# A change to a kernel

A Trainium2 kernel in Tile. Each change is traced through the code before it is run; then its result is given, and at the end why.

## The inputs

From the reference program:

~~~python
D_MODEL = 1024
BATCH = 1
SEQ = 2048
DEPTH = 1
CHUNK = 64
POOL_WIDTH = D_MODEL // 2
POOL_GROUPS = 4
POOL_GROUP_DIM = POOL_WIDTH // POOL_GROUPS
POOL_WINDOWS = (2, 4, 8, 16)
CONV_WIDTH = D_MODEL // 2
CONV_K = 31
D_FF = 4 * D_MODEL
IN_COLS = POOL_WIDTH + 2 * CONV_WIDTH + 2 * D_MODEL
EPS = 1e-6
kernel_name = "hybrid_pool_conformer_conv_gated_block"
_drawn_inputs = setup_inputs
def setup_inputs(seed: int = 0) -> dict:
    key = jax.random.key(seed)
    ks = jax.random.split(key, 20)
    L, D = DEPTH, D_MODEL
    nrm = lambda k, shape, fan_in: jax.random.normal(k, shape, jnp.float32) * (fan_in ** -0.5)
    gain = lambda k, shape: 1.0 + 0.05 * jax.random.normal(k, shape, jnp.float32)
    return {
        "x": jax.random.normal(ks[0], (BATCH, SEQ, D), jnp.float32),
        "norm_mix_pre": gain(ks[1], (L, D)),
        "w_in": nrm(ks[2], (L, D, IN_COLS), D),
        "pool_w": nrm(ks[3], (L, POOL_GROUPS, POOL_GROUP_DIM, POOL_GROUP_DIM), POOL_GROUP_DIM),
        "pool_scale": gain(ks[4], (L, POOL_WIDTH)),
        "w_pool_out": nrm(ks[5], (L, POOL_WIDTH, D), POOL_WIDTH),
        "conv_w": nrm(ks[6], (L, CONV_K, CONV_WIDTH), CONV_K),
        "conv_b": 0.02 * jax.random.normal(ks[7], (L, CONV_WIDTH), jnp.float32),
        "conv_ln_g": gain(ks[8], (L, CONV_WIDTH)),
        "conv_ln_b": 0.02 * jax.random.normal(ks[9], (L, CONV_WIDTH), jnp.float32),
        "w_conv_out": nrm(ks[10], (L, CONV_WIDTH, D), CONV_WIDTH),
        "w_o": nrm(ks[11], (L, D, D), D),
        "norm_mix_post": gain(ks[12], (L, D)),
        "norm_mlp_pre": gain(ks[13], (L, D)),
        "w_up": nrm(ks[14], (L, D, D_FF), D),
        "w_down": nrm(ks[15], (L, D_FF, D), D_FF),
        "norm_mlp_post": gain(ks[16], (L, D)),
    }
def setup_inputs(seed=0):
    import zlib
    import numpy as np
    out = dict(_drawn_inputs(seed))
    spreads = {}
    factors = {'conv_b': 3.583, 'conv_ln_b': 6.818}
    for name, (base, spread) in spreads.items():
        noise = np.random.default_rng([zlib.crc32(name.encode()), seed]).standard_normal(out[name].shape)
        drawn = base * np.exp(spread * noise) if base else spread * noise
        out[name] = __import__('jax').numpy.asarray(drawn.astype(out[name].dtype))
    for name, factor in factors.items():
        out[name] = (out[name] * factor).astype(out[name].dtype)
    return out
~~~

## The kernel

This version passes the check below. Parts that the changes do not touch are left out, as marked.

~~~python
from contextlib import ExitStack, contextmanager
import concourse.bass as bass
import concourse.tile as tile
from concourse import mybir
from concourse._compat import with_exitstack
from concourse.masks import make_identity
F32 = mybir.dt.float32
F32R = mybir.dt.float32r
I32 = mybir.dt.int32
AF = mybir.ActivationFunctionType
ALU = mybir.AluOpType
NOSYNC = mybir.DependencyInfo(mybir.DependencyClass.NoSync, mybir.DependencyReason.SCHED_ONLY)
P = 128
D = 1024
SEQ = 2048
T = 512
TB = 1024
NB = SEQ // TB
DC = D // P
CPS = DC // 2
CW = 512
CC = CW // P
TAPS = 31
DFF = 4096
SLABS = DFF // D
WINDOWS = (2, 4, 8, 16)
HALO = 16
EPS = 1e-6
AHEAD = 260
URGENT = 1500
SQ = 2.0**-24
MAGIC = float(0x5F3759DF)
C_PRE = 0
C_PSC = 8
C_CB = 12
C_LG = 16
C_LB = 20
C_POST = 24
C_MPRE = 32
C_MPOST = 40
C_CNT = 48
C_CW = C_CNT + 4 * HALO
# ... lines 43 to 49 stand in the diff
def block_kernel(
    ctx: ExitStack,
    tc: tile.TileContext,
    xt: bass.AP,
    w_in: bass.AP,
# ... lines 55 to 62 left out
):
    nc = tc.nc
    def pool(name, bufs, stack=ctx, **kw):
        return stack.enter_context(tc.tile_pool(name=name, bufs=bufs, **kw))
    PS = dict(space=bass.MemoryType.PSUM)
    p_const = pool("const", 1)
    p_dram = pool("dram", 1, space=bass.MemoryType.DRAM)
    p_sm = pool("psm", 4)
    p_wr = pool("pwr", 5)
# ... lines 72 to 75 left out
    ps_rb = pool("psrb", 2, **PS)
# ... lines 77 to 80 left out
    def mk(pl, tag, dt=F32, shape=(P, TB)):
        return pl.tile(list(shape), dt, tag=tag, name=nm(tag))
    def dram(tag, shape=(P, TB), dt=F32):
        return p_dram.tile(list(shape), dt, tag=nm(tag), name=nm(tag))
    def two(ap):
        return ap.rearrange("p (c t) -> p c t", c=2)
    def per_token(ap):
        return ap.unsqueeze(1).to_broadcast([P, 2, T])
    def add(o, a, b):
        return nc.vector.tensor_tensor(o, a, b, op=ALU.add)
    def sub(o, a, b):
        return nc.vector.tensor_tensor(o, a, b, op=ALU.subtract)
    def mul(o, a, b):
# ... lines 94 to 99 stand in the diff
        return i
    @contextmanager
    def behind():
        traced = nc.cur_bb.bb.instructions
        last, at = traced[-1], dict(marks)
        yield
        start = next(k for k in reversed(range(len(traced))) if traced[k] is last) + 1
        for i in traced[start:]:
            to = at.get(i.engine, at.get(mybir.EngineType.PE))
            if to is not None:
                tc.add_manual_dep(i, to.name, NOSYNC, reason="background")
    cst = p_const.tile([P, NCONST], F32, tag="cst", name="cst")
# ... lines 112 to 115 left out
    inv_d = p_const.tile([P, 1], F32, tag="invd", name="inv_d")
    nc.gpsimd.memset(inv_d, 1.0 / D)
    inv_c = p_const.tile([P, 1], F32, tag="invc", name="inv_c")
# ... lines 119 to 123 left out
    vd = [dram("vd", (P, TAPS - 1 + SEQ)) for _ in range(CC)]
    ud = [dram("ud", (P, HALO + SEQ)) for _ in range(CC)]
# ... lines 126 to 129 left out
    sad, sbd, mad, x1d = (
# ... lines 131 to 133 left out
    yd, zd, mxd = (
        {(b, c, p): dram(tag, dt=dt) for b in range(NB) for c in range(CC) for p in parts}
        for tag, dt, parts in (("yd", F32, (0,)), ("zd", F32, (0, 1)), ("mxd", F32, (0, 1)))
    )
    fd, lod = {}, {}
    def col(i):
        return cst[:, i : i + 1]
    def split(src, pl, tag):
        hi = mk(pl, tag, F32R)
        lo = mk(pl, tag, F32R)
# ... lines 144 to 160 stand in the diff
        with tc.high_priority(offset=ahead[0]):
            raw = mk(p_wr, "wr")
            load(raw[:, :n], src)
            return split_w(raw, n)
    def passes(n):
# ... lines 166 to 168 left out
    def matmuls(ps, w, at, rhs, start=True, stop=True):
        order = passes(len(rhs))
        for n, (wp, k, xp) in enumerate(order):
            i = nc.tensor.matmul(
                ps,
                w[wp][:, (at + k) * P : (at + k + 1) * P],
                rhs[k][xp],
                start=start and n == 0,
                stop=stop and n == len(order) - 1,
                skip_group_check=True,
            )
        return i
    def psum(lab):
        return ps_mm.tile([P, TB], F32, tag="mm", name=nm(lab))
    def cell_rhs(cells):
        return [
            tuple(part[:, c * T : (c + 1) * T] for part in cell) for cell in cells for c in (0, 1)
        ]
    def product(ps, w, cells, start=True, stop=True):
# ... lines 188 to 195 stand in the diff
                load(raw[q], src[q])
            return raw[q]
        def minus(a, b, op=sub):
            o = mk(p_ws, "ws")
# ... lines 200 to 205 stand in the diff
                s[1] = minus(get(2), get(3), add)
                s[2] = minus(s[1], get(0))
# ... lines 208 to 220 stand in the diff
            sub(o, a, b)
# ... lines 222 to 228 stand in the diff
                ops[i].append(split(x, pl, tag))
                yield
        t1, t2 = [], []
        ops[6] = []
        for j in J:
# ... lines 234 to 237 left out
        ops[4] = []
        for j in J:
            ops[4].append(split(minus(raw(2 + j, 0), t2[j]), pl, tag))
            yield
        for i, cells in ((3, [raw(*c) for c in B[3]]), (5, t1)):
            ops[i] = []
# ... lines 244 to 292 stand in the diff
        else:
            t = sm("s1")
            mul(t, st, q)
            t2 = sm("s2")
            mul(t2, t, q)
# ... lines 298 to 303 left out
        for _ in range(3):
            t = sm("s1")
            mul(t, y, y)
            t2 = sm("s2")
# ... lines 308 to 310 left out
            y = y2
        if q is not None:
            y2 = sm("sy")
            mul(y2, y, q)
# ... lines 315 to 321 stand in the diff
        dg = mk(*tmp, F32R)
        for i, part in enumerate((yh, yl)):
            nc.vector.tensor_tensor(
                dg[:, i * T : (i + 1) * T].rearrange("p (g q) -> p g q", g=G),
                ident.unsqueeze(1).to_broadcast([P, G, P]),
                f32(part).unsqueeze(2).to_broadcast([P, G, P]),
                op=ALU.mult,
            )
        return dg
    def spread_pe(dg, w=None):
        rb = mk(ps_rb, "rb", F32, (P, T))
        for i in (0, 1):
            nc.tensor.matmul(
                rb, ones if w is None else w, dg[:, i * T : (i + 1) * T],
# ... lines 336 to 352 stand in the diff
        def add(self, src, scale=1.0):
            sq = mk(*self.tmp)
            nc.scalar.activation(sq, src, AF.Square, scale=scale)
            if self.ss is None:
                self.ss = sq
            else:
                add(self.ss, self.ss, sq)
        def total(self):
            o = self.ss[:, :T]
            add(o, o, self.ss[:, T:])
            return o
# ... lines 364 to 367 left out
    p_ss = pool("pss", 1, early)
    p_v = pool("pv", 2, early)
    BIG, TR = (p_big, "big"), (p_tr, "tr")
    W = HALO + TB
    def tr(dt=F32):
# ... lines 373 to 379 stand in the diff
            nc.scalar.activation(dst[:, s], src[:, s], AF.Copy, scale=col(gain + 2 * c + i))
    def lazily(make):
        kept = {}
        def get(c, t):
            if (c, t) not in kept:
# ... lines 385 to 430 stand in the diff
            mul(two(x[c, t]), two(x[c, t]), per_token(r[:, t * T : (t + 1) * T]))
            return x[c, t]
        yield from token_parts(ops, lazily(make), *BIG, TR)
    def block_out(a, b):
        if b is None:
            return a
# ... lines 437 to 444 stand in the diff
                if m == 0:
                    sg[t] = g if s is not None else tr()
                    mark(nc.scalar.activation(sg[t], g, AF.Sigmoid))
                else:
                    sg[t, 1] = g
                if t in sg and (t, 1) in sg:
                    o = sg[t]
                    mul(o, o, sg[t, 1])
# ... lines 453 to 460 stand in the diff
                o = tr()
                mark(nc.scalar.copy(o, ps))
# ... lines 463 to 484 stand in the diff
            for k in range(TAPS):
                wk = col(C_CW + c * TAPS + k)
                if k == 0:
                    nc.vector.tensor_scalar(
                        acc, v[:, :TB], wk, col(C_CB + c), op0=ALU.mult, op1=ALU.add
                    )
                else:
# ... lines 492 to 510 stand in the diff
            y[c] = window()
            load(y[c], yd[b, c, 0])
        for t in (0, 1):
            s = slice(t * T, (t + 1) * T)
            rb = mk(ps_rb, "rb", F32, (P, T))
            nc.tensor.matmul(rb, mean_c, sh[:, s], start=True, stop=False)
            nc.tensor.matmul(rb, mean_c, sl[:, s], start=False, stop=True)
            nc.scalar.copy(mu[:, s], rb)
# ... lines 519 to 565 stand in the diff
                add(s2[:, lo:], s[:, lo:], s[:, lo - m : W - m])
                s, m = s2, 2 * m
                yield
            if b == 0:
                mul(
                    s[:, HALO : HALO + w],
                    s[:, HALO : HALO + w],
                    cst[:, C_CNT + g * HALO : C_CNT + g * HALO + w],
                )
# ... lines 575 to 589 stand in the diff
                lo, ps, col(C_PSC + g), f32(hi), op0=ALU.mult, op1=ALU.subtract
            )
            yield
            load(mxd[b, g, 0], f32(hi))
            load(mxd[b, g, 1], f32(lo))
            yield
    def fetch(d, b):
        cells = []
        for c in range(CC):
            hl = mk(*BIG, F32R), mk(*BIG, F32R)
# ... lines 600 to 606 left out
        nxt = fetch_one(keys[0])
# ... lines 608 to 612 left out
    def branch_a(b, mixed, bg):
        def gate_of(k):
            sg = tr()
            load(sg, sad[(b, *k)])
            return sg
        keys = [(c, t) for c in range(CPS) for t in (0, 1)]
        for (c, t), sg in ahead_by_one(keys, gate_of):
            if t == 0:
                w = load_w(w_po[c])
            ps = psum("A")
            for q in (0, 1):
                mark(matmuls(ps[:, q * T : (q + 1) * T], w, CC * q, half(mixed, t)))
            with tc.high_priority(offset=URGENT):
                mark(mul(sg, ps, sg))
            load(mad[b, c, t], sg)
            bg()
    def merge(b, bg):
        z = fetch(zd, b)
        merged = {}
        def gate_of(k):
            sg, ma = tr(), tr()
# ... lines 634 to 636 left out
        keys = [(c, t) for c in range(CPS) for t in (1, 0)]
        for (c, t), (sg, ma) in ahead_by_one(keys, gate_of):
            if t == 1:
                w = load_w(w_co[c])
            ps = psum("B")
# ... lines 642 to 644 left out
            add(sg, sg, ma)
            merged[c, t] = split(sg, *BIG)
            bg()
        return merged
# ... lines 649 to 654 stand in the diff
                ws = [load_w(w_o[2 * c + i]) for i in (0, 1)]
                for t in ts:
                    ps = psum("wo")
                    for i in (0, 1):
                        i_mm = matmuls(
                            ps[:, i * T : (i + 1) * T], ws[i], 0,
                            cell_rhs([merged[k, t] for k in range(CPS)]),
                        )
                    mark(i_mm)
                    o[c, t] = mk(*BIG)
# ... lines 665 to 704 stand in the diff
                if s is not None:
                    mark(add(o, ps, s))
                    ps = o
# ... lines 708 to 718 stand in the diff
                    keep("t3", d)
# ... lines 720 to 807 stand in the diff
            got = [fo()]
            load(got[0], w_down[2 * LAST + o, {5: 2, 6: 0, 1: 0, 3: 1, 7: 0, 4: 3, 2: 1}[i]])
            if i in (5, 7):
                got.append(fo())
# ... lines 812 to 814 left out
        keys = [(o, i) for o in (0, 1) for i in DOWN]
        for (o, i), got in ahead_by_one(keys, fetch_one):
# ... lines 817 to 820 left out
            if i == 7:
                sub(t, t, got[1])
            if i == 6:
                sub(t, s, t)
# ... lines 825 to 841 stand in the diff
        def get(o, q):
            t = mk(p_wr, "wr")
            load(t, raw(o, q))
            return t
        def source(i, o):
# ... lines 847 to 858 left out
            if i == 7:
                t = mk(p_ws, "ws")
                sub(t, get(o, 0), get(o, 2))
                return t
            return get(o, {1: 0, 2: 1, 4: 3}[i])
        def part(i, o):
# ... lines 865 to 873 stand in the diff
                nc.scalar.copy(hi, t)
                load(f32(lo), lows[i, o])
                return hi, lo
        return part
    def token_cells(s, i, b):
        a, m = {
# ... lines 880 to 882 left out
            6: ("t2", None),
            4: ((1, 0), "t2"),
            5: ((0, 1), (0, 0)),
            3: ((1, 1), None),
# ... lines 887 to 892 stand in the diff
                u = 2 * s + j
                t = tr()
                load(t, fd[b, u, a])
# ... lines 896 to 902 stand in the diff
                cells.append((hi, lo))
        return cells
    def down_product(s, i, b, w, cells, bg=None):
        for o in (0, 1):
            ps = psum("down")
# ... lines 908 to 916 left out
    class Finish:
        def __init__(self, b, t):
            self.b, self.t, self.sq, self.x = b, t, Squares(TR), {}
        def cell(self, c, y):
            self.sq.add(y, SQ)
            gained(y, y, C_MPOST, c)
            self.x[c] = y
        def fetch(self, c):
            x = mk(*BIG)
            load(x, x1d[self.b, c, self.t])
# ... lines 927 to 933 stand in the diff
            self.rb = spread_pe(dg)
            yield 1
        def finish(self, c):
            x, y = self.x.pop(c)
# ... lines 938 to 940 left out
    def finish_steps(b, t, y):
# ... lines 942 to 945 left out
        f.ss = f.sq.total()
        yield from f.root()
        for c in y:
            f.fetch(c)
            yield 1
# ... lines 951 to 959 stand in the diff
        if s == LAST or b == 0:
            w = [part(i, o) for o in (0, 1)]
        cells = nxt
        if n + 1 < len(jobs):
            nxt = token_cells(*jobs[n + 1])
# ... lines 965 to 975 left out
        def bg():
            with behind():
                for g in list(left):
                    if next(g, None) is None:
                        left.remove(g)
# ... lines 981 to 996 left out
    for g in left:
        drain(g)
# ... lines 999 to 1002 left out
    fin.ss = fin.sq.total()
    drain(fin.root())
    for c in (2, 3, 0, 1):
        fin.finish(c)
def kernel(**inputs):
# ... lines 1008 to 1028 left out
    params = np.concatenate(
        [
            cols(g["norm_mix_pre"]),
            cols(g["pool_scale"]),
            cols(g["conv_b"]),
            cols(g["conv_ln_g"]),
# ... lines 1035 to 1057 left out
    args = [nc.dram_tensor(k, a.shape, F32, kind="ExternalInput").ap() for k, a in arrays.items()]
    args.append(nc.dram_tensor("out", (NB, CPS, 2, P, TB), F32, kind="ExternalOutput").ap())
# ... lines 1060 to 1064 left out
~~~

## The check

Each version is built for the chip and then run in the instruction-level simulator with its race detector on. The run must end, and the outputs must be finite and agree with the reference within bounds. A version can fail by a data race, a semaphore race, a deadlock, NaN or inf, wrong values, a read of memory that it has not written, or a refusal by the build. The simulator fills memory that was never written with NaN and refuses most reads of bytes that still belong to an earlier tile. Tile gives a tile its slot at its first write; tiles of one tag take their slots in the order in which the code first writes them, while other ready work may be reordered; a deadlock over slots is found when the kernel is built.

## Change 1, to the kernel above

~~~diff
--- before.py
+++ after.py
@@ -43,7 +43,7 @@
 NCONST = C_CW + CC * TAPS
 GLU, POOL, GA, GB = (((4, 2), (5, 3)), ((0, 1),), ((6, 8), (7, 9)), ((10, 12), (11, 13)))
 IN_OCTS = GLU + POOL + GA + GB
-ORDER = (7, 1, 2, 6, 4, 5, 3)
+EARLY, LATE = (1, 2), (7, 6, 4, 5, 3)
 def f32(ap):
     return ap.bitcast(F32)
 @with_exitstack
@@ -94,6 +94,8 @@
         return nc.vector.tensor_tensor(o, a, b, op=ALU.mult)
     def load(o, src):
         return nc.sync.dma_start(o, src)
+    def store(o, src):
+        return nc.scalar.dma_start(o, src)
     marks = {}
     def mark(i):
         marks[i.ins.engine] = i.ins
@@ -144,17 +146,14 @@
         nc.scalar.copy(hi, src)
         sub(lo, src, f32(hi))
         return hi, lo
-    def split_w(src, n=TB, key=None, b=0):
+    def split_w(src, n=TB, low=None):
         hi = mk(p_wh, "wh", F32R)
         lo = mk(p_wl, "wl", F32R)
         nc.scalar.copy(hi[:, :n], src[:, :n])
-        if key is not None and b:
-            load(f32(lo), lod[key])
-            return hi, lo
-        sub(lo[:, :n], src[:, :n], f32(hi[:, :n]))
-        if key is not None:
-            lod[key] = dram("lod")
-            load(lod[key], f32(lo))
+        if low is None:
+            sub(lo[:, :n], src[:, :n], f32(hi[:, :n]))
+        else:
+            load(f32(lo), low)
         return hi, lo
     ahead = [AHEAD]
     def load_w(src, n=TB):
@@ -188,8 +187,9 @@
         rhs = cell_rhs(cells)
         for q in (0, 1):
             mark(matmuls(ps[:, q * T : (q + 1) * T], w, 4 * q, rhs, start, stop))
-    def weight_parts(src, key, b):
-        raw, s = {}, {}
+    kept = {}
+    def weight_parts(src, key, b, keep, raw):
+        s, later = {}, []
         def get(q):
             if q not in raw:
                 raw[q] = mk(p_wr, "wr")
@@ -200,6 +200,12 @@
             op(o, a, b)
             return o
         def source(i):
+            if i in (1, 2, 4):
+                return get({1: 0, 2: 1, 4: 3}[i])
+            if keep and b:
+                t = mk(p_wr, "wr")
+                load(t, kept[key, i, "sum"])
+                return t
             if i == 7:
                 return minus(get(0), get(2))
             if i == 6:
@@ -208,13 +214,23 @@
                 return s[2]
             if i == 5:
                 return s[1]
-            if i == 3:
-                return minus(get(1), s[2])
-            return get({1: 0, 2: 1, 4: 3}[i])
+            return minus(get(1), s[2])
+        def save(i, what, tile):
+            kept[key, i, what] = dram("kept")
+            later.append((kept[key, i, what], f32(tile)))
         def part(i):
             with tc.high_priority(offset=ahead[0]):
-                return split_w(source(i), key=(key, i), b=b)
-        return part
+                t = source(i)
+                w = split_w(t, low=kept[key, i, "low"] if keep and b else None)
+            if keep and not b:
+                save(i, "low", w[1])
+                if i not in (1, 2, 4):
+                    save(i, "sum", t)
+            return w
+        def flush():
+            while later:
+                load(*later.pop())
+        return part, flush
     def token_parts(ops, raw, pl, tag, tmp):
         def minus(a, b):
             o = mk(*tmp)
@@ -222,7 +238,7 @@
             return o
         J = (0, 1)
         B = [(0, 0), (1, 0)], [(0, 1), (1, 1)], [(2, 0), (3, 0)], [(2, 1), (3, 1)]
-        for i, cells in ((7, None), (1, B[0]), (2, B[2])):
+        for i, cells in ((1, B[0]), (2, B[2]), (7, None)):
             ops[i] = []
             for j in J:
                 x = minus(raw(2 + j, 1), raw(j, 1)) if cells is None else raw(*cells[j])
@@ -244,49 +260,80 @@
             for j in J:
                 ops[i].append(split(cells[j], pl, tag))
                 yield
-    def octet(src, key, b, ops, sink, tmp, lab, bg):
-        def held(ps):
-            s = mk(*tmp)
+    class Parts:
+        def __init__(self, gen):
+            self.ops = {}
+            self.gen = gen(self.ops)
+        def step(self):
+            next(self.gen, None)
+        def need(self, i):
+            while len(self.ops.get(i, ())) < 2:
+                next(self.gen)
+            return self.ops[i]
+    class Octet:
+        def __init__(self, src, u, b, parts, sink, lab, keep=False, raw=None):
+            self.parts, self.sink, self.lab = parts, sink, lab
+            self.raw = raw or {}
+            self.weight, self.flush = weight_parts(src[u], (lab, u), b, keep, self.raw)
+            self.ps = {}
+        def held(self, ps):
+            s = tr()
             mark(nc.scalar.copy(s, ps))
             return s
-        part = weight_parts(src[key], (lab, key), b)
-        y = psum(lab)
-        product(y, part(7), ops[7], stop=False)
-        s7 = held(y)
-        bg()
-        x = psum(lab)
-        product(x, part(1), ops[1], stop=False)
-        s1 = held(x)
-        bg()
-        z = psum(lab)
-        product(z, part(2), ops[2])
-        sink(0, 0, z, s1)
-        bg()
-        product(x, part(6), ops[6], start=False, stop=False)
-        s2 = held(x)
-        bg()
-        product(y, part(4), ops[4], start=False)
-        sink(1, 0, y, s2)
-        bg()
-        product(x, part(5), ops[5], start=False, stop=False)
-        sink(1, 1, x, s7)
-        bg()
-        product(x, part(3), ops[3], start=False)
-        sink(0, 1, x, None)
-        bg()
+        def run(self, i, then, bg):
+            w, cells = self.weight(i), self.parts.need(i)
+            if then is not None:
+                self.parts.need(then)
+            acc = {1: "x", 2: "z", 7: "y", 6: "x", 4: "y", 5: "x", 3: "x"}[i]
+            new = i in (1, 2, 7)
+            if new:
+                self.ps[acc] = psum(self.lab)
+            ps = self.ps[acc]
+            product(ps, w, cells, start=new, stop=i in (2, 4, 3))
+            self.flush()
+            if i == 1:
+                self.s1 = self.held(ps)
+            elif i == 2:
+                self.sink(0, 0, ps, self.s1)
+            elif i == 7:
+                self.s7 = self.held(ps)
+            elif i == 6:
+                self.s2 = self.held(ps)
+            elif i == 4:
+                self.sink(1, 0, ps, self.s2)
+            elif i == 5:
+                self.sink(1, 1, ps, self.s7)
+            else:
+                self.sink(0, 1, ps, None)
+            bg()
+    def run_octets(octets, bg):
+        jobs = [(o, i) for o in octets[:2] for i in EARLY]
+        jobs += [(o, i) for o in octets[:2] for i in LATE]
+        jobs += [(o, i) for o in octets[2:] for i in EARLY + LATE]
+        for n, (o, i) in enumerate(jobs):
+            o.run(i, jobs[n + 1][1] if n + 1 < len(jobs) else None, bg)
+            if n == 3:
+                o.raw.clear()
+    G = T // P
     def small(tag, n, dt=F32):
-        return mk(p_sm, tag, dt, (P, T // P))[:, :n]
-    def root_pe(ss, inv_n):
-        st = mk(ps_rb, "rb", F32, (P, T))[:, : T // P]
-        for g in range(T // P):
+        return mk(p_sm, tag, dt, (P, 2 * G))[:, :n]
+    def root_acc(st, ss, inv_n, at=0, start=None, stop=True):
+        for g in range(G):
             nc.tensor.matmul(
-                st[:, g : g + 1], ss[:, g * P : (g + 1) * P], inv_n, start=True, stop=True
+                st[:, at + g : at + g + 1], ss[:, g * P : (g + 1) * P], inv_n,
+                start=start is None or (start and g == 0), stop=stop, skip_group_check=True,
             )
-        return st
+    def root_psum():
+        return mk(ps_rb, "rb", F32, (P, T))
+    def root_pe(*ss, inv_n):
+        st = root_psum()
+        for t, s in enumerate(ss):
+            root_acc(st, s, inv_n, t * G)
+        return st[:, : len(ss) * G]
     def root_dve(st, q=None):
-        G = T // P
+        n = st.shape[1]
         def sm(tag, dt=F32):
-            return small(tag, G, dt)
+            return small(tag, n, dt)
         a = sm("sa")
         if q is None:
             nc.vector.tensor_scalar(a, st, EPS, None, op0=ALU.add)
@@ -315,7 +362,6 @@
             y = y2
         return y
     def spread_dve(y, tmp):
-        G = T // P
         yh, yl = small("sp", G, F32R), small("sq", G, F32R)
         nc.vector.tensor_copy(yh, y)
         sub(yl, y, f32(yh))
@@ -336,17 +382,19 @@
                 start=(i == 0), stop=(i == 1),
             )
         return rb
-    def inv_rms(ss, inv_n, tmp, q=None):
+    def spread_now(st, tmp):
         with tc.high_priority(offset=URGENT):
-            return spread_pe(spread_dve(root_dve(root_pe(ss, inv_n), q), tmp))
-    def inv_rms_steps(ss, inv_n, tmp, got):
-        yield 1
-        st = root_pe(ss, inv_n)
-        yield 1
-        dg = spread_dve(root_dve(st), tmp)
-        yield 1
-        got(spread_pe(dg))
-        yield
+            return spread_pe(spread_dve(root_dve(st), tmp))
+    def spread_steps(y, tmp, lag, got):
+        halves = range(y.shape[1] // G)
+        dgs = [spread_dve(y[:, t * G : (t + 1) * G], tmp) for t in halves]
+        yield lag
+        for t in halves:
+            got(t, spread_pe(dgs[t]))
+    def inv_rms_steps(ss, inv_n, tmp, lag, got):
+        st = root_pe(*ss, inv_n=inv_n)
+        yield lag
+        yield from spread_steps(root_dve(st), tmp, lag, got)
     class Squares:
         def __init__(self, tmp):
             self.tmp, self.ss = tmp, None
@@ -373,7 +421,7 @@
         return mk(*TR, dt)
     def window(n=TB):
         return mk(p_v, "v", F32, (P, n))
-    ORDER_X = ((2, 1), (0, 1), (3, 1), (1, 1), (0, 0), (1, 0), (2, 0), (3, 0))
+    ORDER_X = tuple((c, t) for t in (0, 1) for c in (0, 1, 2, 3))
     def gained(dst, src, gain, c):
         for i in (0, 1):
             s = slice(i * T, (i + 1) * T)
@@ -385,46 +433,71 @@
                 kept[c, t] = make(c, t)
             return kept[c, t]
         return get
-    def load_x(b):
-        x = {}
-        for c, t in ORDER_X:
+    def load_x(b, x, keys=ORDER_X):
+        for c, t in keys:
             x[c, t] = mk(*BIG)
             load(x[c, t], xt[b, c, t])
         return x
+    def squares_of(x, t, st):
+        for c in range(CPS):
+            sq = tr()
+            nc.scalar.activation(sq, x[c, t], AF.Square)
+            for i in (0, 1):
+                root_acc(
+                    st, sq[:, i * T : (i + 1) * T], inv_d,
+                    start=c + i == 0, stop=c + i == CPS,
+                )
+    x0, r0 = {}, {}
+    first_raw = ({}, {})
+    def first_half():
+        with tc.high_priority(offset=URGENT):
+            load_x(0, x0, ORDER_X[:CPS])
+            for raw, q in ((first_raw[0], 0), (first_raw[0], 1), (None, 0), (first_raw[1], 0)):
+                if raw is None:
+                    load(cst, params)
+                    load_x(0, x0, ORDER_X[CPS:])
+                    continue
+                raw[q] = mk(p_wr, "wr")
+                load(raw[q], w_in[0 if raw is first_raw[0] else 1, q])
+            st = root_psum()
+            squares_of(x0, 0, st)
+            for c in range(CPS):
+                gained(x0[c, 0], x0[c, 0], C_PRE, c)
+            r0[0] = spread_now(st[:, :G], TR)
+    def second_half():
+        with tc.high_priority(offset=URGENT):
+            st = root_psum()
+            squares_of(x0, 1, st)
+            for c in (2, 0, 3, 1):
+                gained(x0[c, 1], x0[c, 1], C_PRE, c)
+        yield 1
+        with tc.high_priority(offset=URGENT):
+            r0[1] = spread_now(st[:, :G], TR)
     def first_parts(ops):
-        r = {}
-        with tc.high_priority(offset=URGENT):
-            x = load_x(0)
-            load(cst, params)
-            for t in (1, 0):
-                sq = Squares(TR)
-                for c in (2, 0, 3, 1):
-                    sq.add(x[c, t])
-                r[t] = inv_rms(sq.total(), inv_d, TR)
-                for c in (2, 0, 3, 1):
-                    gained(x[c, t], x[c, t], C_PRE, c)
         def make(c, t):
             with tc.high_priority(offset=URGENT):
-                mul(two(x[c, t]), two(x[c, t]), per_token(r[t]))
-            return x[c, t]
-        yield from token_parts(ops, lazily(make), *BIG, TR)
+                mul(two(x0[c, t]), two(x0[c, t]), per_token(r0[t]))
+            return x0[c, t]
+        return token_parts(ops, lazily(make), *BIG, TR)
     r_in = {}
     def in_stats(b):
         r = mk(p_ss, "r")
-        for t in (1, 0):
+        for t in (0, 1):
             sq = Squares(TR)
             for c in range(CPS):
                 x = tr()
                 load(x, xt[b, c, t])
                 yield 1
                 sq.add(x)
+            yield 1
             ss = sq.total()
-            yield from inv_rms_steps(
-                ss, inv_d, TR, lambda rb: nc.scalar.copy(r[:, t * T : (t + 1) * T], rb)
-            )
+            yield 3
+            def got(_, rb):
+                nc.scalar.copy(r[:, t * T : (t + 1) * T], rb)
+            yield from inv_rms_steps([ss], inv_d, TR, 3, got)
         r_in[b] = r
     def input_parts(b, ops):
-        x = load_x(b)
+        x = load_x(b, {})
         r = r_in[b]
         def make(c, t):
             gained(x[c, t], x[c, t], C_PRE, c)
@@ -437,8 +510,8 @@
         o = tr()
         mark(add(o, a, b))
         return o
-    def glu(b, ops, bg):
-        for u in (0, 1):
+    def glu(b, parts, raw=(None, None)):
+        def one(u):
             sg = {}
             def sink(m, t, ps, s):
                 g = block_out(ps, s)
@@ -453,8 +526,9 @@
                     for i in (0, 1):
                         at = TAPS - 1 + b * TB + t * T
                         load(vd[2 * u + i][:, at : at + T], o[:, i * T : (i + 1) * T])
-            octet(w_in, u, b, ops, sink, TR, "glu", bg)
-    def pool_in(b, ops, bg):
+            return Octet(w_in, u, b, parts, sink, "glu", True, raw[u])
+        return [one(0), one(1)]
+    def pool_in(b, parts):
         def sink(m, t, ps, s):
             o = block_out(ps, s)
             if o is ps:
@@ -463,22 +537,26 @@
             for i in (0, 1):
                 at = HALO + b * TB + t * T
                 load(ud[2 * m + i][:, at : at + T], o[:, i * T : (i + 1) * T])
-        octet(w_in, 2, b, ops, sink, TR, "pool", bg)
-    def gate(b, ops, at, to, lab, bg):
-        for u in (0, 1):
+        return [Octet(w_in, 2, b, parts, sink, "pool", True)]
+    def gate(b, parts, at, to, lab):
+        def one(u):
             def sink(m, t, ps, s):
                 g = block_out(ps, s)
                 o = tr() if g is ps else g
                 mark(nc.scalar.activation(o, g, AF.Sigmoid))
-                load(to[b, u + 2 * m, t], o)
-            octet(w_in, at + u, b, ops, sink, TR, lab, bg)
-    def conv_steps(b):
-        sm = mk(p_ss, "sm")
+                store(to[b, u + 2 * m, t], o)
+            return Octet(w_in, at + u, b, parts, sink, lab, True)
+        return [one(0), one(1)]
+    sums = {}
+    def conv_steps(b, groups):
+        def get(c):
+            v = window(TAPS - 1 + TB)
+            load(v, vd[c][:, b * TB : b * TB + TAPS - 1 + TB])
+            return v
         v = None
-        for c in range(CC):
+        for c in groups:
             if v is None:
-                v = window(TAPS - 1 + TB)
-                load(v, vd[c][:, b * TB : b * TB + TAPS - 1 + TB])
+                v = get(c)
                 yield 1
             nv = None
             acc = mk(p_y, "y")
@@ -492,19 +570,20 @@
                     nc.vector.scalar_tensor_tensor(
                         acc, v[:, k : k + TB], wk, acc, op0=ALU.mult, op1=ALU.add
                     )
-                if k == 15 and c + 1 < CC:
-                    nv = window(TAPS - 1 + TB)
-                    load(nv, vd[c + 1][:, b * TB : b * TB + TAPS - 1 + TB])
+                if k == 15 and c != groups[-1]:
+                    nv = get(c + 1)
                 yield
             v = nv
             if c == 0:
-                nc.vector.tensor_copy(sm, acc)
+                sums[b] = mk(p_ss, "sm")
+                nc.vector.tensor_copy(sums[b], acc)
             else:
-                add(sm, sm, acc)
+                add(sums[b], sums[b], acc)
             load(yd[b, c, 0], acc)
             yield
-        sh, sl = split(sm, *TR)
-        yield 1
+    def norm_steps(b, lag):
+        sh, sl = split(sums[b], *TR)
+        yield lag
         mu = mk(p_y, "y")
         y = {}
         def prefetch(c):
@@ -519,47 +598,55 @@
             prefetch(t)
         yield 1
         ss = mk(p_ss, "sm")
+        sq = {}
         for c in range(CC):
             sub(y[c], y[c], mu)
             load(yd[b, c, 0], y[c])
-            sq = ss if c == 0 else tr()
-            nc.scalar.activation(sq, y[c], AF.Square)
+            sq[c] = ss if c == 0 else tr()
+            nc.scalar.activation(sq[c], y[c], AF.Square)
             if c + 2 < CC:
                 prefetch(c + 2)
+            if c > 1:
+                add(ss, ss, sq[c - 1])
             yield 1
+        add(ss, ss, sq[CC - 1])
+        yield lag
+        r = mk(p_ss, "r")
+        halves = [ss[:, t * T : (t + 1) * T] for t in (0, 1)]
+        def got(t, rb):
+            nc.scalar.copy(r[:, t * T : (t + 1) * T], rb)
+            prefetch(t)
+        yield from inv_rms_steps(halves, inv_c, TR, lag, got)
+        yield 1
+        hl = {}
+        for c in range(CC + 1):
+            if c < CC:
+                mul(y[c], y[c], r)
+                sg, ln = tr(), tr()
+                nc.scalar.activation(sg, y[c], AF.Sigmoid, scale=col(C_LG + c), bias=col(C_LB + c))
+                nc.scalar.activation(ln, y[c], AF.Identity, scale=col(C_LG + c), bias=col(C_LB + c))
+                if c + 2 < CC:
+                    prefetch(c + 2)
             if c:
-                add(ss, ss, sq)
-        r = mk(p_ss, "r")
-        for t in (0, 1):
-            s = slice(t * T, (t + 1) * T)
-            yield from inv_rms_steps(
-                ss[:, s], inv_c, TR, lambda rb: nc.scalar.copy(r[:, s], rb)
-            )
-            prefetch(t)
-        yield 1
-        for c in range(CC):
-            mul(y[c], y[c], r)
-            sg, ln = tr(), tr()
-            nc.scalar.activation(sg, y[c], AF.Sigmoid, scale=col(C_LG + c), bias=col(C_LB + c))
-            nc.scalar.activation(ln, y[c], AF.Identity, scale=col(C_LG + c), bias=col(C_LB + c))
-            if c + 2 < CC:
-                prefetch(c + 2)
-            yield 1
-            mul(ln, ln, sg)
-            hl = split(ln, *TR)
-            yield
-            for i, part in enumerate(hl):
-                load(zd[b, c, i], f32(part))
-            yield
+                for i, part in enumerate(hl):
+                    load(zd[b, c - 1, i], f32(part))
+                yield
+            if c < CC:
+                yield 1
+                mul(ln, ln, sg)
+                hl = split(ln, *TR)
+                yield
     def pool_steps(b):
         pw = []
+        def get(g):
+            s, u = window(W), tr()
+            load(s, ud[g][:, b * TB : b * TB + W])
+            load(u, ud[g][:, HALO + b * TB : HALO + b * TB + TB])
+            return s, u
+        s, u = get(0)
+        yield 1
         for g in range(CC):
-            w = WINDOWS[g]
-            s, m = window(W), 1
-            load(s, ud[g][:, b * TB : b * TB + W])
-            u = tr()
-            load(u, ud[g][:, HALO + b * TB : HALO + b * TB + TB])
-            yield 1
+            w, m = WINDOWS[g], 1
             while m < w:
                 lo = HALO - (w - 2 * m)
                 s2 = window(W)
@@ -575,15 +662,16 @@
             nc.vector.scalar_tensor_tensor(
                 u, s[:, HALO:], 1.0 / w, u, op0=ALU.mult, op1=ALU.subtract
             )
-            yield
             hl = split(u, *TR)
             if not pw:
                 pw.append(load_w(w_pool, CW))
-            yield 1
+            if g + 1 < CC:
+                s, u = get(g + 1)
+            yield 2
             ps = psum("mix")
             for t in (0, 1):
-                s = slice(t * T, (t + 1) * T)
-                matmuls(ps[:, s], pw[0], g, [tuple(p[:, s] for p in hl)])
+                h = slice(t * T, (t + 1) * T)
+                matmuls(ps[:, h], pw[0], g, [tuple(p[:, h] for p in hl)])
             hi, lo = tr(F32R), tr(F32R)
             nc.scalar.activation(hi, ps, AF.Copy, scale=col(C_PSC + g))
             nc.vector.scalar_tensor_tensor(
@@ -649,6 +737,7 @@
     q2 = {}
     def out_proj(b, merged, halves, bg):
         o, x, rbs = {}, {}, {}
+        chain = None
         for ts in halves:
             sq = {t: Squares(TR) for t in ts}
             for c in range(CPS):
@@ -665,40 +754,58 @@
                     sq[t].add(ps)
                     gained(o[c, t], ps, C_POST, c)
                     bg()
+                    if chain is not None:
+                        with behind():
+                            next(chain, None)
             for t in ts:
-                for c in (2, 0, 3, 1) if t else (0, 1, 2, 3):
+                for c in range(CPS):
                     x[c, t] = mk(*BIG)
                     load(x[c, t], xt[b, c, t])
-                rbs[t] = inv_rms(sq[t].total(), inv_d, TR)
+            def roots(ts=ts, sq=sq):
+                def got(k, rb):
+                    rbs[ts[k]] = rb
+                with tc.high_priority(offset=URGENT):
+                    ss = [sq[t].total() for t in ts]
+                    st = root_pe(*ss, inv_n=inv_d)
+                    y = root_dve(st)
+                    g = spread_steps(y, TR, 1, got)
+                    next(g)
+                yield 1
+                drain(g)
+            chain = roots()
         def make(c, t):
             mul(two(o[c, t]), two(o[c, t]), per_token(rbs[t]))
             add(x[c, t], x[c, t], o[c, t])
             load(x1d[b, c, t], x[c, t])
             gained(o[c, t], x[c, t], C_MPRE, c)
             return o[c, t]
-        return lazily(make)
+        return chain, lazily(make)
     def mlp_scale(b, buf):
+        st = None
         for t in (0, 1):
-            sq = Squares(TR)
-            x = {}
-            for c in range(CPS + 1):
-                if c < CPS:
-                    x[c] = buf()
-                    load(x[c], x1d[b, c, t])
-                if c:
-                    sq.add(x[c - 1])
+            sq = Squares(buf)
+            for c in range(0, CPS, 2):
+                x = [mk(*buf) for _ in (0, 1)]
+                for i in (0, 1):
+                    load(x[i], x1d[b, c + i, t])
                 yield 1
+                sq.add(x[0])
+                sq.add(x[1])
+            yield 1
             ss = sq.total()
             yield 1
-            st = root_pe(ss, inv_d)
-            yield 1
-            r = root_dve(st)
-            q = p_const.tile([P, T // P], F32, tag=f"q{b}{t}", name=f"q{b}{t}")
-            mul(q, r, r)
-            q2[b, t] = q
-            yield
-    def mlp_up(b, ops, bg):
-        for u in range(2 * SLABS):
+            if st is None:
+                st = root_psum()
+            root_acc(st, ss, inv_d, t * G)
+        yield 1
+        r = root_dve(st[:, : 2 * G])
+        q = p_const.tile([P, 2 * G], F32, tag=f"q{b}", name=f"q{b}")
+        mul(q, r, r)
+        for t in (0, 1):
+            q2[b, t] = q[:, t * G : (t + 1) * G]
+        yield
+    def mlp_up(b, parts):
+        def one(u):
             f = {}
             def sink(m, t, ps, s):
                 o = tr()
@@ -708,11 +815,11 @@
                 mark(nc.scalar.activation(o, ps, AF.Relu))
                 nc.scalar.activation(o, o, AF.Square)
                 f[m, t] = o
-                def keep(i, cell):
+                def keep(i, cell, how=load):
                     fd[b, u, i] = dram("fd")
-                    load(fd[b, u, i], cell)
+                    how(fd[b, u, i], cell)
                 if (m, t) != (0, 1) or not b:
-                    keep((m, t), o)
+                    keep((m, t), o, store)
                 if len(f) == 4:
                     d = tr()
                     sub(d, f[1, 1], f[0, 1])
@@ -720,88 +827,127 @@
                     if b:
                         sub(o, o, f[0, 0])
                         keep("t1", o)
-                    e = tr()
-                    add(e, d, f[0, 0])
-                    keep("t2", e)
+                    if b or u >= 6:
+                        e = tr()
+                        add(e, d, f[0, 0])
+                        keep("t2", e)
                     if b:
                         h = tr()
                         sub(h, f[1, 0], e)
                         keep("t4", h)
-            octet(w_up, u, b, ops, sink, TR, "up", bg)
+            return Octet(w_up, u, b, parts, sink, "up")
+        return [one(u) for u in range(2 * SLABS)]
     def none():
         pass
-    def driver(n, *gens):
-        gens = list(gens)
-        def bg(k=n):
-            left = k
+    def chain_of(*gens):
+        for g in gens:
+            yield from g
+    class Lane:
+        def __init__(self, rate, *gens):
+            self.rate, self.gens, self.credit, self.wait = rate, list(gens), 0, 0
+        def __call__(self):
+            if self.wait:
+                self.wait -= 1
+                return
+            self.credit += self.rate
+            while self.credit >= 1 and self.gens:
+                self.credit -= 1
+                n = next(self.gens[0], 0)
+                if n == 0:
+                    self.gens.pop(0)
+                    self.credit += 1
+                elif n:
+                    self.wait, self.credit = n - 1, 0
+        def empty(self):
             with behind():
-                while left and gens:
-                    left -= 1
-                    try:
-                        if next(gens[0]) and k < ALL:
-                            break
-                    except StopIteration:
-                        gens.pop(0)
-        return bg
-    def steps(gen):
-        def bg():
-            next(gen, None)
-        return bg
+                for g in self.gens:
+                    drain(g)
+            self.gens = []
+    lanes = []
+    def bg():
+        with behind():
+            for lane in lanes:
+                lane()
     def drain(gen):
         for _ in gen:
             pass
-    ALL = 10000
-    ops = {}
-    drain(first_parts(ops))
+    def empty():
+        for lane in lanes:
+            lane.empty()
+        lanes.clear()
+    def run(*octets):
+        run_octets([o for group in octets for o in group], bg)
+    first_half()
     clear_halos()
     ahead[0] = 45
-    glu(0, ops, none)
-    ahead[0] = AHEAD
-    stats, conv = in_stats(1), conv_steps(0)
-    pool_in(0, ops, driver(2, stats))
-    bg = driver(3, pool_steps(0), stats, conv)
-    gate(0, ops, 3, sad, "ga", bg)
-    gate(0, ops, 5, sbd, "gb", bg)
+    parts = Parts(first_parts)
+    lanes += [Lane(1, second_half())]
+    o1, o2 = glu(0, parts, first_raw)
+    tail = Lane(1.9, conv_steps(0, (0,)))
+    stats = Lane(1, in_stats(1))
+    def then(f, o, at=LATE[-1]):
+        was = o.run
+        def run(i, *a):
+            was(i, *a)
+            if i == at:
+                f()
+        o.run = run
+        return o
+    def after_glu():
+        ahead[0] = AHEAD
+        lanes.append(tail)
+    pi = pool_in(0, parts)[0]
+    run(
+        [then(after_glu, o1), then(lambda: lanes.append(stats), o2)],
+        [then(lambda: tail.gens.append(chain_of(pool_steps(0), conv_steps(0, (1, 2, 3)))), pi)],
+        gate(0, parts, 3, sad, "ga"),
+        gate(0, parts, 5, sbd, "gb"),
+    )
+    stats.empty()
+    rest = tail.gens
     mixed = fetch(mxd, 0)
-    ops = {}
-    parts = input_parts(1, ops)
-    branch_a(0, mixed, steps(parts))
-    drain(parts)
-    pooled, conv1 = pool_steps(1), conv_steps(1)
-    bg = driver(4, conv, pooled)
-    glu(1, ops, bg)
-    pool_in(1, ops, bg)
-    gate(1, ops, 3, sad, "ga", bg)
-    gate(1, ops, 5, sbd, "gb", bg)
-    with behind():
-        drain(conv)
-    bg = driver(2, pooled, conv1)
+    parts = Parts(lambda ops: input_parts(1, ops))
+    lanes.clear()
+    branch_a(0, mixed, parts.step)
+    lanes += [Lane(3.4, *rest, pool_steps(1), norm_steps(0, 1))]
+    run(
+        pool_in(1, parts),
+        glu(1, parts),
+        gate(1, parts, 3, sad, "ga"),
+        gate(1, parts, 5, sbd, "gb"),
+    )
+    empty()
+    lanes += [Lane(1, conv_steps(1, (0, 1, 2, 3)))]
     merged = merge(0, bg)
-    raw = out_proj(0, merged, ((1, 0),), driver(6, pooled, conv1))
-    with behind():
-        drain(pooled)
+    lanes[0].rate = 6
+    chain, raw = out_proj(0, merged, ((0, 1),), bg)
+    conv1 = lanes.pop()
     mixed = fetch(mxd, 1)
-    ops = {}
-    parts = token_parts(ops, raw, *BIG, TR)
-    branch_a(1, mixed, steps(parts))
-    drain(parts)
-    bg = driver(3, conv1, mlp_scale(0, window))
-    mlp_up(0, ops, bg)
-    with behind():
-        drain(conv1)
-    bg(ALL)
+    parts = Parts(lambda ops: token_parts(ops, raw, *BIG, TR))
+    n = [0]
+    def step():
+        n[0] += 1
+        if n[0] <= 3:
+            next(chain, None)
+        else:
+            parts.step()
+    branch_a(1, mixed, step)
+    conv1.rate = 2.3
+    conv1.gens.append(norm_steps(1, 2))
+    lanes.append(conv1)
+    run(mlp_up(0, parts))
+    empty()
     early.close()
     p_fo = pool("pfo", 5)
     def fo(dt=F32):
         return mk(p_fo, "fo", dt)
     merged = merge(1, none)
-    raw = out_proj(1, merged, ((1,), (0,)), none)
-    ops = {}
-    drain(token_parts(ops, raw, *BIG, TR))
+    chain, raw = out_proj(1, merged, ((0,), (1,)), none)
+    parts = Parts(lambda ops: token_parts(ops, raw, *BIG, TR))
     acc = {}
     LAST = SLABS - 1
     DOWN = (5, 6, 1, 3, 7, 4, 2)
-    sums, lows = {}, {}
+    wsum, lows = {}, {}
     def last_weights():
         def fetch_one(k):
             o, i = k
@@ -825,17 +971,17 @@
             if i == 3:
                 sub(t, t, s)
             if i in (5, 6, 3, 7):
-                sums[i, o] = dram("sums")
-                load(sums[i, o], t)
+                wsum[i, o] = dram("wsum")
+                load(wsum[i, o], t)
             if i in (5, 6):
                 s = t
             hi, lo = split(t, *TR)
             yield 1
             lows[i, o] = dram("lows")
             load(lows[i, o], f32(lo))
-    bg = driver(1, mlp_scale(1, fo), last_weights())
-    mlp_up(1, ops, bg)
-    bg(ALL)
+    def scales():
+        for b in range(NB):
+            yield from mlp_scale(b, (p_fo, "fo"))
     def weights_down(s):
         raw = lambda o, q: w_down[2 * s + o, q]
         held = {}
@@ -865,9 +1011,9 @@
             with tc.high_priority(offset=AHEAD):
                 if s < LAST:
                     return split_w(source(i, o))
-                if (i, o) in sums:
+                if (i, o) in wsum:
                     t = mk(p_wr, "wr")
-                    load(t, sums[i, o])
+                    load(t, wsum[i, o])
                 else:
                     t = source(i, o)
                 hi, lo = mk(p_wh, "wh", F32R), mk(p_wl, "wl", F32R)
@@ -887,6 +1033,8 @@
         }[i]
         if b and m is not None:
             a, m = {4: "t4", 5: "t1"}[i], None
+        if i == 6 and not b and s < LAST:
+            a, m = "t3", (0, 0)
         with tc.high_priority(offset=AHEAD):
             cells = []
             for j in (0, 1):
@@ -896,7 +1044,12 @@
                 if m is not None:
                     t2 = tr()
                     load(t2, fd[b, u, m])
-                    sub(t, t, t2)
+                    if i == 6:
+                        add(t, t, t2)
+                        fd[b, u, "t2"] = dram("fd")
+                        load(fd[b, u, "t2"], t)
+                    else:
+                        sub(t, t, t2)
                 hi, lo = fo(F32R), tr(F32R)
                 nc.scalar.copy(hi, t)
                 sub(lo, t, f32(hi))
@@ -927,7 +1080,7 @@
             self.x[c] = x, self.x[c]
         def root(self):
             yield 1
-            st = root_pe(self.ss, inv_d)
+            st = root_pe(self.ss, inv_n=inv_d)
             yield 1
             dg = spread_dve(root_dve(st, q2[self.b, self.t]), TR)
             yield 1
@@ -951,9 +1104,15 @@
             f.finish(c)
     jobs = [(s, i, b) for s in range(LAST) for i in DOWN for b in range(NB)]
     jobs += [(LAST, i, b) for b in range(NB) for i in DOWN]
+    lanes += [Lane(1, chain), Lane(1, scales(), last_weights())]
+    octs = mlp_up(1, parts)
+    got = []
+    then(lambda: got.append(token_cells(*jobs[0])), octs[-1], LATE[-3])
+    run(octs)
+    empty()
     left, y, part = [], {}, {}
     fin = None
-    nxt = token_cells(*jobs[0])
+    nxt = got[0]
     for n, (s, i, b) in enumerate(jobs):
         if i == DOWN[0] and (s == LAST or b == 0):
             part = weights_down(s)
~~~

### Trace

1. The diff, in order.
- `EARLY, LATE` replace `ORDER`.
- `store` issues DMAs on ACT.
- `split_w` takes `low`.
- `weight_parts` gains `kept`, `keep`, `raw` and `flush` (tags wr, ws, wl).
- `token_parts` builds ops 1, 2, 7 first.
- `octet` becomes `Parts`, `Octet` and `run_octets` (tag mm, 2 banks a tile).
- `small` is twice as wide; `root_acc`, `root_psum` and `spread_steps` use tag rb (2 slots).
- `first_half` loads x0 and preloads three wr tiles; `second_half` squares and scales x0 for t=1.
- `conv_steps` is split from `norm_steps`; `pool_steps` prefetches.
- `out_proj` returns a chain; `mlp_scale` moves to fo; "t2" is partly derived later.
- `Lane` replaces `driver`; `token_cells(*jobs[0])` moves into `mlp_up(1)`.

2. Is the product sum still right? `run` maps 1→x (new), 2→z, 7→y (new), 6→x, 4→y, 5→x, 3→x. The old octet made x = 1+6+5+3, y = 7+4, z = 2, with s1 after 1, s7 after 7 and s2 after 6. The new holds fall at the same points, and the sinks get the same pairs. The last sink is still (0,1), which `mlp_up` needs for `sub(o, o, f[0, 0])`. Closed.

3. Accumulating PSUM in `squares_of`: `start=c + i == 0, stop=c + i == CPS`. The trips run c=0..3, i=0,1; start is true only at (0,0), and 4 is reached only at (3,1). Inside, `start is None or (start and g == 0)` flags column 0 alone. Are columns 1 to 3 then added onto stale data? The Trainium skill's PSUM page says a first_mm matmul clears the bits of the whole 2 KiB bank over its quadrants, and a matmul without it overwrites where the bit is clear. rb is [128,512] F32, one bank, and M is 128, so all four quadrants clear. Columns 1 to 3 overwrite on their first product and add after. In `root_pe` and `mlp_scale` every column is one matmul with start=True; the clearing touches bits, not data. Closed.

4. rb slots at the start. r0[0] takes one slot, second_half's `st` the other, and r0[1] takes the slot freed once `root_dve` has read `st`. Is r0[1] named in time? Job list: n=0 (o1,1), 1 (o1,2), 2 (o2,1), 3 (o2,2), 4 (o1,7). n=3 calls `need(7)`, which asks for raw(2,1). The lane has had bg after n=0 (to `yield 1`, wait 0) and after n=1 (r0[1] set). Ops 1 and 2 need only t=0, from `first_half`. Closed, a trip early.

5. wr, 5 slots. first_raw holds w_in[0] q0, q1 and w_in[1] q0; o2's job 2 adds q1, four in all. At n=3 `o.raw.clear()` empties o2's dictionary, the same object that `weight_parts` holds since it is non-empty. o1 adds q2 for part 7, then q3 for part 6. o2's tiles have no reader after their splits, so a slot comes free. o2 reloads later from `src[q]`. Closed.

6. `kept`. For b=0 each part saves "low", and 7, 6, 5, 3 save "sum"; keys are ((lab,u),i,what), all distinct. For b=1 `source` loads "sum" or raw 0, 1, 3, and "low" for all seven. `flush` issues the stores after the product, in b=0's trace, long before b=1 reads them. s[1] lives from 6 to 5, s[2] from 6 to 3; the tile made for 3 follows s[1]'s store. The `up` octets pass keep=False and recompute both. Closed.

7. mm slots while two octets interleave. At n=4 x1, x2, y1 are live; z1 and z2 end at their sinks. The pool count is left out, but with rb's two banks at most three 2-bank slots fit. y2 is first written after y1 and x1 end. Could background `psum("mix")` block? It would wait for y1, whose remaining matmuls use slots already held; `behind` puts edges only on background instructions, so foreground work goes on. Closed.

8. Background against sources. `conv_steps(0, (0,))` is appended after o1's part 3, whose sink stored vd[0]. Pool and conv 1 to 3 are appended after pi. For b=1, `pool_steps(1)` reads ud written by pi at n=8. The lane first runs `rest`: conv 0 has about 33 yields, the pool about 23, the other convs about 99, some 155 in all; the tail gets about 40 calls at 1.9, or 76. About 80 remain, at 3.4 a call 23 calls, past n=8. Closed.

9. One-slot tags. "sm": sums[0] is read by `split(sums[b], *TR)` before norm's `ss` is first written, and conv(1) starts after `empty()`. "r": r_in[1] is read by the lazy makes in ops 1, 2, 7, traced in branch_a's steps; norm's r comes later. Windows (2 slots): pool drops s before `get(g + 1)`, conv and pool share one lane in sequence, and norm prefetches c+2 after y[c]'s last reader. Norm's sum: c=2 adds sq[1], c=3 adds sq[2], the end adds sq[3]. Closed.

10. `out_proj` chains. In out_proj(1) the second half steps the first chain up to four times; two complete it, so rbs[0] exists. The second chain runs in a lane: two bg calls, again before n=3's `need(7)`. For out_proj(0), branch_a gives three steps to the chain before `parts.step`. In both, `st` is freed by `root_dve` before the second rbs is spread, so two slots suffice.

11. `mlp_scale` keeps `st` over yields in rb. Its first write comes after about four yields, past n=3, when both rbs have had their last reader traced. The scales for b=1 start after about ten yields, after all x1d[1] stores from the makes. On fo, one accumulator, two x and two squares make five of 5 slots. Closed.

12. fo at the hook: job 4 of the last octet is n=53, so 54 bg calls have passed. Scales use 20; last_weights has 14 keys with one printed yield each and some lines left out. At two yields a key the total is 48, so it has ended when token_cells takes its two fo tiles. More hidden yields would leave three slots; those lines are not printed.

13. "t2": for b=0, u<6, job i=6 loads "t3" and (0,0), adds, and stores `fd[b, u, "t2"]`. DOWN has 6 before 4, its reader. t3 = f11−f01, plus f00 equals the old e. u=6,7 and b=1 still save it in `mlp_up`. Closed.

14. TR. The first pair adds one f[0,0] for the second octet beside t1, t2 (four tiles), s7 and s2, about eight. The TR count is left out, so no deadlock can be shown; in those stretches the conv and scales lanes take no tr tile.

15. Weighing. Every printed access has its writer traced first, and the slot counts that can be formed hold. The riskiest new access is op 7's read of r0[1] or rbs[1], closed by the lane ending at n=1 before `need(7)` at n=3. The residual risk is a slot deadlock in TR or fo, whose deciding lines are not all printed. The forecast is that the version passes.

Verdict before the run: it passes the check (chance of passing: 77 in 100).

### Result

The version passed the check. It also gave the right result on a Trainium2 chip.

## Why change 1 passed

A near version deadlocked:

~~~text
DeadlockException: Deadlock detected!
Tile wr_335_648 (needed by I-649, InstDMACopy from kernel.py::96) is waiting for a slot of tag 'wr' of pool 'pwr' (bufs=5); all of that tag's slots are held by wr_229_232, wr_230_234, wr_235_245, wr_304_541, wr_317_593.
If the tiles on a line above must be live at the same time, raise bufs= for their tag or give some of them another tag.
  line 1214, in kernel: with tile.TileContext(nc) as tc:
~~~

From that version to this one (the hunks that bear on the fault; 9 others are left out):

~~~diff
--- before.py
+++ after.py
@@ -274,5 +274,6 @@
         def __init__(self, src, u, b, parts, sink, lab, keep=False, raw=None):
             self.parts, self.sink, self.lab = parts, sink, lab
-            self.weight, self.flush = weight_parts(src[u], (lab, u), b, keep, raw or {})
+            self.raw = raw or {}
+            self.weight, self.flush = weight_parts(src[u], (lab, u), b, keep, self.raw)
             self.ps = {}
         def held(self, ps):
@@ -312,15 +313,15 @@
         for n, (o, i) in enumerate(jobs):
             o.run(i, jobs[n + 1][1] if n + 1 < len(jobs) else None, bg)
+            if n == 3:
+                o.raw.clear()
     G = T // P
     def small(tag, n, dt=F32):
         return mk(p_sm, tag, dt, (P, 2 * G))[:, :n]
-    def root_acc(st, cells, inv_n, at=0, start=True, stop=True):
-        for k, ss in enumerate(cells):
-            for g in range(G):
-                nc.tensor.matmul(
-                    st[:, at + g : at + g + 1], ss[:, g * P : (g + 1) * P], inv_n,
-                    start=start and k == 0, stop=stop and k == len(cells) - 1,
-                    skip_group_check=True,
-                )
+    def root_acc(st, ss, inv_n, at=0, start=None, stop=True):
+        for g in range(G):
+            nc.tensor.matmul(
+                st[:, at + g : at + g + 1], ss[:, g * P : (g + 1) * P], inv_n,
+                start=start is None or (start and g == 0), stop=stop, skip_group_check=True,
+            )
     def root_psum():
         return mk(ps_rb, "rb", F32, (P, T))
~~~

The easiest place to break was the 'wr' slots while two octets interleave. `first_raw` hands o1 w_in[0] q0 and q1 and o2 w_in[1] q0; o2's part 2 loads q1. In the near version `weight_parts` kept o2's dictionary until o2's late parts, which read q0 and q1 again. o1's part 7 then loads q2, the fifth tile, and part 6 loads q3 through `minus(get(2), get(3), add)`.

The message shows that state: five held tiles, and `wr_335_648` waiting with bufs=5. Mapping those names to q0, q1, q0, q1, q2 and the waiter to q3 is likely; the message does not name the quarters. o1's q0, q1 and q2 are still needed by parts 6 and 3, and o2's pair is read again only after o1 finishes, so nothing can free a slot.

Here `if n == 3: o.raw.clear()` runs when `o` is the second octet. The dictionary passed to `weight_parts` is `self.raw`, so later `get` calls load fresh tiles and the old pair dies after its early splits. o1 then needs four slots of five. The deciding rule, from the code and message: a tile whose last reader is traced later keeps its slot.

The near version's `root_acc` also set `start` for every column of the first cell, which by the PSUM page clears the other columns' bits, so a call with several cells would lose partial sums; that was not run.

The trace in hindsight. The forecast was right. Step 5 decided it: four 'wr' tiles at n=3, two more for parts 7 and 6, and the clear that frees o2's pair. The near message settles that its count was the critical one. False in step 5: "since it is non-empty"; the object is shared because `self.raw` itself is passed, empty or not. False in step 8: "the other convs about 99" is 97 (1 + 3 x 32), so the total is 153, not 155. Also false there is the 76: in `Lane`, a numbered yield sets `credit` to 0 and a yield of 2 skips a call, so the 40 calls make 60 steps and 93 remain, not about 80. At 3.4 a call that is 28 calls, so the order after n=8 still holds. Step 3's bank-clearing account is what the near `root_acc` lacked. Steps 7, 12 and 14 rested on left-out counts or yields; the pass settles that no slot deadlock arises there.

To carry over. When two weight streams sharing one tag are interleaved, count the tiles still due a later read at the point where both are open, and check that a line ends the idle stream's cached tiles before the other asks for its last one.
